# A change to a kernel

A Trainium2 kernel in Tile for eight cores. Each change is traced through the code before it is run; then its result is given, and at the end why.

## The inputs

From the reference program:

~~~python
D_MODEL = 1024
BATCH = 1
SEQ = 1024
DEPTH = 1
N_META = 16
SSD_HEAD_DIM = 64
SSD_INNER = D_MODEL
SSD_HEADS = SSD_INNER // SSD_HEAD_DIM
SSD_GROUPS = 2
SSD_STATE = 128
SSD_CONV = 4
CHUNK = 128
SB_HEAD_DIM = 64
SB_WIDTH = D_MODEL
SB_HEADS = SB_WIDTH // SB_HEAD_DIM
Q_BLOCK = 128
MIX_WIDTH = SSD_INNER + SB_WIDTH
D_FF = 256 * ((8 * D_MODEL // 3 + 255) // 256)
FFN_CONV = 3
EPS = 1e-6
XBC_WIDTH = SSD_INNER + 2 * SSD_GROUPS * SSD_STATE
OFF_Z = 0
OFF_XBC = OFF_Z + SSD_INNER
OFF_DT = OFF_XBC + XBC_WIDTH
OFF_Q = OFF_DT + SSD_HEADS
OFF_K = OFF_Q + SB_WIDTH
OFF_V = OFF_K + SB_WIDTH
IN_COLS = OFF_V + SB_WIDTH
kernel_name = "hymba_ssd_stickbreaking_convffn_layer"
_drawn_inputs = setup_float32
def setup_float32(seed: int = 0) -> dict:
    key = jax.random.key(0)
    ks = jax.random.split(key, 20)
    f32 = jnp.float32
    def gain(k, n):
        return 1.0 + 0.05 * jax.random.normal(k, (DEPTH, n), f32)
    dt0 = jnp.exp(jax.random.uniform(ks[5], (DEPTH, SSD_HEADS), f32,
                                     math.log(1e-3), math.log(1e-1)))
    dt_bias = dt0 + jnp.log(-jnp.expm1(-dt0))
    return {
        "x": jax.random.normal(ks[0], (BATCH, SEQ, D_MODEL), f32),
        "meta_tokens": jax.random.normal(ks[1], (N_META, D_MODEL), f32),
        "mix_pre_g": gain(ks[2], D_MODEL),
        "w_in": jax.random.normal(ks[3], (DEPTH, D_MODEL, IN_COLS), f32) * D_MODEL ** -0.5,
        "ssd_conv_w": jax.random.normal(ks[4], (DEPTH, SSD_CONV, XBC_WIDTH), f32) * SSD_CONV ** -0.5,
        "ssd_conv_b": 0.01 * jax.random.normal(ks[6], (DEPTH, XBC_WIDTH), f32),
        "ssd_dt_bias": dt_bias,
        "ssd_a_log": jnp.log(jax.random.uniform(ks[7], (DEPTH, SSD_HEADS), f32, 1.0, 16.0)),
        "ssd_d": 1.0 + 0.1 * jax.random.normal(ks[8], (DEPTH, SSD_HEADS), f32),
        "ssd_norm_g": gain(ks[9], SSD_INNER),
        "sb_norm_g": gain(ks[10], SB_WIDTH),
        "w_out": jax.random.normal(ks[11], (DEPTH, MIX_WIDTH, D_MODEL), f32) * MIX_WIDTH ** -0.5,
        "mix_post_g": gain(ks[12], D_MODEL),
        "ffn_pre_g": gain(ks[13], D_MODEL),
        "w_up": jax.random.normal(ks[14], (DEPTH, D_MODEL, 2 * D_FF), f32) * D_MODEL ** -0.5,
        "ffn_conv_w": jax.random.normal(ks[15], (DEPTH, FFN_CONV, D_FF), f32) * FFN_CONV ** -0.5,
        "ffn_conv_b": 0.01 * jax.random.normal(ks[16], (DEPTH, D_FF), f32),
        "w_down": jax.random.normal(ks[17], (DEPTH, D_FF, D_MODEL), f32) * D_FF ** -0.5,
        "ffn_post_g": gain(ks[18], D_MODEL),
    }
def setup_float32(seed=0):
    import zlib
    import numpy as np
    out = dict(_drawn_inputs(seed))
    spreads = {}
    factors = {'ssd_conv_b': 6.711, 'ffn_conv_b': 8.0}
    for name, (base, spread) in spreads.items():
        noise = np.random.default_rng([zlib.crc32(name.encode()), seed]).standard_normal(out[name].shape)
        drawn = base * np.exp(spread * noise) if base else spread * noise
        out[name] = __import__('jax').numpy.asarray(drawn.astype(out[name].dtype))
    for name, factor in factors.items():
        out[name] = (out[name] * factor).astype(out[name].dtype)
    return out
def setup_inputs():
    return {k: jnp.asarray(v).astype(jnp.bfloat16) for k, v in setup_float32(0).items()}
~~~

## The kernel

This version passes the check below.

~~~python
from concourse import bass, mybir
from concourse.replica_groups import get_cc_xor_peer_info
P = 128
L = 1040
LP = 1152
KT = 8
D = 1024
DFF = 2816
NM = DFF // 128
OFF_XBC = 1024
OFF_DT = OFF_XBC + 1536
OFF_Q = OFF_DT + 16
OFF_K = OFF_Q + 1024
OFF_V = OFF_K + 1024
EPS = 1e-6
W = 130
CH = [(0, 384), (384, 384), (768, 272)]
NJ = [3, 6, 9]
BF = mybir.dt.bfloat16
F32 = mybir.dt.float32
AF = mybir.ActivationFunctionType
OP = mybir.AluOpType
ET = mybir.EngineType
def input_shard_spec():
    eight = ("core_a", "core_b", "hbm")
    return {
        "x": (None, eight, None),
        "ssd_dt_bias": (None, eight),
        "ssd_a_log": (None, eight),
        "ssd_d": (None, eight),
    }
def kernel(tc, ins, outs):
    nc = tc.nc
    x, meta = ins["x"][0], ins["meta_tokens"][:, :]
    w_in = ins["w_in"][0].rearrange("(k p) c -> p k c", p=P)
    w_out_d = ins["w_out"][0].rearrange("(k p) c -> p k c", p=P)
    w_up_d = ins["w_up"][0].rearrange("(k p) c -> p k c", p=P)
    w_down_d = ins["w_down"][0].rearrange("(k p) c -> p k c", p=P)
    out = outs[0][0]
    V, S, G, T = nc.vector, nc.scalar, nc.gpsimd, nc.tensor
    ALL = [list(range(8))]
    ds = bass.ds
    pidt = nc.tensor.partition_id()
    pida = nc.scalar.partition_id()
    with (
        tc.sbuf_pool(name="cst", bufs=1) as cp,
        tc.psum_pool(name="ps", bufs=1) as pp,
    ):
        phase = [None]
        def after(inst):
            if phase[0] is not None:
                phase[0].__exit__(None, None, None)
                phase[0] = None
            if inst is not None:
                phase[0] = tc.issue_after(inst.ins)
                phase[0].__enter__()
        def pst(shape, dt=F32, name="t", tag="t", bufs=None):
            bufs = bufs or {"t": 3, "s": 3, "a": 2}[tag]
            return pp.tile(shape, dt, name=name, tag=tag, bufs=bufs, padded_shape=[P, 512] if dt == F32 else [P, 1024])
        def pst3(a, b, name, tag="t"):
            return pst([P, a * b], name=name, tag=tag)[:].rearrange("p (a b) -> p a b", b=b)
        def warm(n, tag="a"):
            t = pst([P, 512], name="warm", tag=tag)
            for _ in range(n):
                T.matmul(t[:], ones[:], wrm[:], start=True, stop=True)
        NR, NS = 6, 4
        slabs = [cp.tile([P, KT, 512], BF, name="slab", tag="slab", bufs=NS) for _ in range(NS)]
        def carve(i, off, n):
            return slabs[i][:].rearrange("p a b -> p (a b)")[:, off:off + n]
        xw = carve(3, 0, D)
        xm = carve(1, 0, D)[0:16, :]
        nc.sync.dma_start(out=xw, in_=x)
        nc.sync.dma_start(out=xm, in_=meta)
        pid = nc.sync.partition_id()
        ident = cp.tile([P, P], BF, name="ident")
        G.memset(ident[:], 1.0)
        G.affine_select(ident[:], ident[:], pattern=[[1, P]], base=0, channel_multiplier=-1,
                        compare_op=OP.is_equal, fill=0.0)
        prow1 = cp.tile([P, P], BF, name="prow1")
        prow2 = cp.tile([P, P], BF, name="prow2")
        V.memset(prow1[:], 0.0)
        V.memset(prow2[:], 0.0)
        prowc = cp.tile([16, P], BF, name="prowc")
        V.memset(prowc[:], 0.0)
        prowm = cp.tile([8, P], BF, name="prowm")
        S.dma_start(out=prowm[:], in_=ins["mix_pre_g"][0].rearrange("(k p) -> k p", p=P))
        triN = cp.tile([P, P], BF, name="triN")
        G.memset(triN[:], -8.0)
        G.affine_select(triN[:], triN[:], pattern=[[-1, P]], base=0, channel_multiplier=1,
                        compare_op=OP.is_ge, fill=0.0)
        onesN = cp.tile([P, P], BF, name="onesN")
        G.memset(onesN[:], -8.0)
        ones = cp.tile([P, P], BF, name="ones")
        G.memset(ones[:], 1.0)
        wrm = cp.tile([P, 512], BF, name="wrm")
        V.memset(wrm[:], 0.0)
        triU = cp.tile([P, P], BF, name="triU")
        G.memset(triU[:], 1.0)
        G.affine_select(triU[:], triU[:], pattern=[[1, P]], base=0, channel_multiplier=-1,
                        compare_op=OP.is_ge, fill=0.0)
        negm = cp.tile([P, P], BF, name="negm")
        V.memset(negm[:], 0.0)
        G.affine_select(negm[:], negm[:], pattern=[[1, P]], base=0, channel_multiplier=-1,
                        compare_op=OP.is_ge, fill=-1e30)
        nhalf = cp.tile([P, 16], F32, name="nhalf")
        G.memset(nhalf[:], -0.5)
        epsc = cp.tile([P, 1], F32, name="epsc")
        G.memset(epsc[:], EPS)
        wout = cp.tile([P, 16, D], BF, name="wout")
        pc1 = cp.tile([P, P], F32, name="pc1")
        pcc = cp.tile([P, 16], F32, name="pcc")
        pcm = cp.tile([P, 8], F32, name="pcm")
        pc2 = cp.tile([P, P], F32, name="pc2")
        send_sb = cp.tile([P, 8, W], BF, name="send_sb")
        send_ssd = cp.tile([P, 8, W], BF, name="send_ssd")
        recv_sb = cp.tile([P, 8, W], BF, name="recv_sb")
        recv_ssd = cp.tile([P, 8, W], BF, name="recv_ssd")
        r_ssd = cp.tile([P, W], F32, name="r_ssd")
        gmf = cp.tile([P, 8], F32, name="gmf")
        hT = cp.tile([P, KT, W], BF, name="hT")
        wup_t = {}
        def dep(q, on, cls=mybir.DependencyClass.Sync):
            tc.add_manual_dep(q.ins, on.ins.name, mybir.DependencyInfo(cls, mybir.DependencyReason.DATA), reason="order")
        def load_wup(pool, tag, bufs, m, gate=None):
            t = pool.tile([P, KT, 512], BF, name=tag, tag=tag, bufs=bufs)
            for o, base in ((0, 0), (256, DFF)):
                q = nc.sync.dma_start(out=t[:, :, o:o + 256], in_=w_up_d[:, :, base + m * 256:base + (m + 1) * 256])
                if gate is not None:
                    dep(q, gate)
            for e in range(2):
                wup_t[2 * m + e] = (t, e * 128)
        s1 = tc.sbuf_pool(name="s1", bufs=1, side="right")
        s1p = s1.__enter__()
        s2 = tc.sbuf_pool(name="s2", bufs=1)
        s2p = s2.__enter__()
        xs_ = carve(2, 1040, D)
        win = s1p.tile([P, KT, 898], BF, name="win")
        cq, ck, cv, cdt, cxs, cB, cC, cz = 0, 128, 256, 384, 386, 514, 642, 770
        def load_win(c, off, n=128):
            nc.sync.dma_start(out=win[:, :, c:c + n], in_=w_in[:, :, ds(off, n)])
        load_win(cq, pid * 128 + OFF_Q)
        load_win(ck, pid * 128 + OFF_K)
        cw_d = ins["ssd_conv_w"][0]
        cb_d = ins["ssd_conv_b"][:, :]
        for r, off in ((0, pid * 128), (1, (pid // 4) * 128 + 1024), (2, (pid // 4) * 128 + 1280)):
            nc.sync.dma_start(out=prowc[4 * r:4 * r + 4, :], in_=cw_d[:, ds(off, 128)])
            nc.sync.dma_start(out=prowc[12 + r:13 + r, :], in_=cb_d[:, ds(off, 128)])
        alog = s2p.tile([P, 2], BF, name="alog")
        dtb = s2p.tile([P, 2], BF, name="dtb")
        dsk = s2p.tile([P, 1], BF, name="dsk")
        gposts = {nt: cp.tile([P, D * nt // P], BF, name=f"gpost{nt}") for nt in (32,)}
        def tr_params(dst, src, on=None):
            n = src.shape[0]
            t = pst([P, n], BF, name="tp", tag="a")
            q = T.transpose(t[:], src[:], ident[0:n, 0:n])
            if on is not None:
                dep(q, on, mybir.DependencyClass.NoSync)
            V.tensor_copy(dst[:], t[:])
        tm_ = pst([P, 8], BF, name="tp")
        T.transpose(tm_[:], prowm[:], ident[0:8, 0:8])
        V.tensor_copy(pcm[:], tm_[:])
        xnT = s1p.tile([P, KT, LP + 4], BF, name="xnT")
        V.memset(xnT[:, :, 0:4], 0.0)
        V.memset(xnT[:, :, 4 + L:4 + LP], 0.0)
        bc_all = s1p.tile([P, 9, 536], BF, name="bc_all")
        qz = s2p.tile([P, 2, L], BF, name="qz")
        kT = s2p.tile([P, LP], BF, name="kT")
        vz = s2p.tile([P, 9, 4, 64], BF, name="vz")
        sp = [[s2p.tile([P, NJ[c], CH[c][1]], BF, name=f"sp{h}{c}") for c in range(3)] for h in range(2)]
        Ss = [[s2p.tile([P, NJ[c], CH[c][1]], BF, name=f"S{h}{c}") for c in range(3)] for h in range(2)]
        pre = carve(0, 0, L + 3)
        preq = carve(0, 1044, 528).rearrange("p (r c) -> p r c", r=2)
        snd = carve(0, 1572, 536)
        yb = carve(0, 2304, L)
        act3 = [carve(1, r * LP, LP) for r in range(3)]
        zr = carve(2, 0, L)
        Btok = carve(2, 1040, 1152).rearrange("p (c n) -> p c n", n=P)
        Xdd = carve(2, 2192, 1152).rearrange("p (c h d) -> p c h d", h=2, d=64)
        Xdtz = carve(3, 0, 2304).rearrange("p (c h d) -> p c h d", h=4, d=64)
        prev = carve(3, 2304, 1152).rearrange("p (c n) -> p c n", n=P)
        dtr = s2p.tile([P, 9, 2], F32, name="dtr")
        V.memset(qz[64:128, 0, :], 0.0)
        V.memset(qz[0:64, 1, :], 0.0)
        V.memset(vz[:, :, 1:3, :], 0.0)
        V.memset(pre[:, 0:3], 0.0)
        for r in range(3):
            V.memset(act3[r][:, L:LP], 0.0)
        for h in range(2):
            for c in range(3):
                for i in range(2):
                    G.memset(Ss[h][c][:, 3 * c + i, i * 128:(i + 1) * 128], 0.0)
        ss = s1p.tile([P, 9], F32, name="ss")
        rstd = s1p.tile([P, 9], F32, name="rstd")
        junk = carve(2, 2192, D)
        cacc = s1p.tile([P, L], BF, name="cacc")
        last_sp = []
        last_mm = []
        coll = tc.collective(replica_groups=ALL, shared_outs=[xnT[:, :, 20:1044], bc_all[:, 1:9, :], recv_ssd[:], recv_sb[:]], sems=7)
        cc = coll.__enter__()
        incs = []
        xms = carve(1, D, D)[0:16, :]
        junk2 = carve(0, 3072, D)
        pl0 = S.preload_act_table_set("natural_log_exp_and_others")
        last_r = []
        def norm(i, n, src, dst, on=None):
            q = S.activation(junk[0:n, 0:512], src[:, 0:512], AF.Square, scale=1.0 / 32, accum_out=ss[0:n, i:i + 1])
            dep(q, pl0, mybir.DependencyClass.NoSync)
            q2 = V.tensor_tensor_reduce(junk2[0:n, 0:512], src[:, 512:1024], src[:, 512:1024], 1.0 / D, EPS, OP.mult, OP.add,
                                   accum_out=ss[0:n, i + 2:i + 3])
            S.activation(ss[0:n, i:i + 1], ss[0:n, i:i + 1], AF.Ln, bias=ss[0:n, i + 2:i + 3])
            if on is not None:
                dep(q, last_r[-1], mybir.DependencyClass.NoSync)
                dep(q2, on, mybir.DependencyClass.NoSync)
            last_r.append(S.activation(rstd[0:n, i:i + 1], ss[0:n, i:i + 1], AF.Exp, scale=-0.5))
            for o in range(0, D, 512):
                V.tensor_scalar(dst[:, o:o + 512], src[:, o:o + 512], rstd[0:n, i:i + 1], None, op0=OP.mult)
        norm(0, P, xw, xs_)
        xmine = carve(0, 0, D).rearrange("p (k c) -> p k c", c=P)
        for h4 in range(4):
            t = pst([P, 256], name="tx", tag="a")
            for a in range(2):
                T.matmul(t[:, a * 128:(a + 1) * 128], xs_[:, (h4 * 2 + a) * 128:(h4 * 2 + a + 1) * 128], ident[:],
                         start=a == 0, stop=a == 1)
            sl = slice(h4 * 2, h4 * 2 + 2)
            gate = V.tensor_tensor(xmine[:, sl, :], t[:].rearrange("p (k c) -> p k c", c=P),
                                   pcm[:, sl].unsqueeze(2).to_broadcast([P, 2, P]), op=OP.mult)
            incs.append(cc.remote_dma_broadcast_einops(xnT[:, sl, 20:1044], xmine[:, sl, :], remote_sem=cc.sems[3 + h4],
                                                       repeat="R p k c -> S p k (R c)"))
        warm(6, "s")
        norm(1, 16, xm, xms, gate)
        dep(S.preload_act_table_set("softplus"), last_r[-1], mybir.DependencyClass.NoSync)
        for k0 in (0, 4):
            t = pst([P, 512], BF, name="th", tag="t")[:].rearrange("p (a b) -> p a b", b=P)
            for a in range(4):
                T.transpose(t[:, a, :], xw[:, (k0 + a) * 128:(k0 + a + 1) * 128], ident[:])
            V.tensor_copy(hT[:, k0:k0 + 4, 2:W], t)
        V.tensor_copy(snd[:, 520:536].rearrange("p (k c) -> p k c", c=2), hT[:, :, W - 2:W])
        def gated(**kw):
            q = nc.sync.dma_start(**kw)
            dep(q, gate)
            return q
        for c_, off, n in ((cB, (pid // 4) * 128 + (OFF_XBC + 1024), 128), (cC, (pid // 4) * 128 + (OFF_XBC + 1280), 128),
                           (cv, pid * 128 + OFF_V, 128), (cdt, pid * 2 + OFF_DT, 2),
                           (cxs, pid * 128 + OFF_XBC, 128), (cz, pid * 128, 128)):
            gated(out=win[:, :, c_:c_ + n], in_=w_in[:, :, ds(off, n)])
        gated(out=alog[:], in_=ins["ssd_a_log"][:, :].to_broadcast([P, 2]))
        gated(out=dtb[:], in_=ins["ssd_dt_bias"][:, :].to_broadcast([P, 2]))
        for h in range(2):
            gated(out=dsk[64 * h:64 * h + 64, :], in_=ins["ssd_d"][:, h:h + 1].to_broadcast([64, 1]))
        for i, nm in enumerate(["ssd_norm_g", "sb_norm_g", "mix_post_g", "ffn_pre_g"]):
            gated(out=prow1[8 * i + 8:8 * i + 16, :], in_=ins[nm][0].rearrange("(k p) -> k p", p=P))
        gated(out=prow2[0:66, :], in_=ins["ffn_conv_w"][0].rearrange("t (m p) -> (t m) p", p=P))
        gated(out=prow2[66:88, :], in_=ins["ffn_conv_b"][0].rearrange("(m p) -> m p", p=P))
        for nt in (32,):
            nw = D * nt // P
            for n in range(P // nt):
                gated(out=gposts[nt][nt * n:nt * n + nt, :], in_=ins["ffn_post_g"][:, n * nw:(n + 1) * nw].to_broadcast([nt, nw]))
        for h4 in range(4):
            cc.wait_inc(cc.sems[3 + h4], incs[h4], acquire=[xnT[:, h4 * 2:h4 * 2 + 2, 20:1044]])
        incs.clear()
        def proj(c, col):
            c0, cw = CH[c]
            t = pst([P, cw], name="tj")
            for k in range(KT):
                T.matmul(t[:], win[:, k, col:col + 128], xnT[:, k, 4 + c0:4 + c0 + cw], start=k == 0, stop=k == KT - 1)
            return t
        def scores(c):
            c0, cw = CH[c]
            for j in range(NJ[c] - 1, -1, -1):
                lo = max(0, j * 128 - c0)
                for h in range(2):
                    t = pst([P, cw], name="tz", tag="s")
                    last_mm.append(T.matmul(t[:, lo:cw], kT[:, j * 128:(j + 1) * 128], qz[:, h, c0 + lo:c0 + cw], start=True, stop=True))
                    last_sp.append(S.activation(sp[h][c][:, j, lo:cw], t[:, lo:cw], AF.Softplus, scale=0.125))
                    if j >= 3 * c:
                        n = min(128, cw - lo)
                        G.affine_select(sp[h][c][:, j, lo:lo + n], sp[h][c][:, j, lo:lo + n], pattern=[[1, n]],
                                        base=0, channel_multiplier=-1, compare_op=OP.is_gt, fill=0.0)
                    if j < NJ[c] - 1:
                        lo1 = max(0, (j + 1) * 128 - c0)
                        if j == NJ[c] - 2:
                            G.tensor_copy(Ss[h][c][:, j, lo1:cw], sp[h][c][:, j + 1, lo1:cw])
                        else:
                            V.tensor_tensor(Ss[h][c][:, j, lo1:cw], Ss[h][c][:, j + 1, lo1:cw],
                                            sp[h][c][:, j + 1, lo1:cw], op=OP.add)
        def conv(dst, src, n, r, E=V):
            for k in range(4):
                w = pcc[:, 4 * r + k:4 * r + k + 1]
                if k == 0:
                    E.tensor_scalar(dst, src[:, 0:n], w, None, op0=OP.mult)
                else:
                    q = E.scalar_tensor_tensor(dst, src[:, k:k + n], w, dst, op0=OP.mult, op1=OP.add)
            return q
        lastv = [None]
        def xsp(c):
            c0, cw = CH[c]
            t = proj(c, cxs)
            V.tensor_copy(pre[:, 3 + c0:3 + c0 + cw], t[:])
        def xsc(c):
            c0, cw = CH[c]
            lastv[0] = conv(cacc[:, c0:c0 + cw], pre[:, c0:c0 + cw + 3], cw, 0)
        bcg = []
        def bcq():
            r4 = pidt % 4
            for r, col in ((0, cB), (1, cC)):
                t = pst([P, 263], name="tbc")
                for k in range(KT):
                    T.matmul(t[:], win[:, k, col:col + 128], xnT[:, k, ds(r4 * 260 + 1, 263)], start=k == 0, stop=k == KT - 1)
                V.tensor_copy(preq[:, r, 0:263], t[:])
                bcg.append(None)
                bcg[-1] = conv(snd[:, r * 260:(r + 1) * 260], preq[:, r, :], 260, r + 1)
            incs.append(cc.remote_dma_broadcast_einops(bc_all[:, 1:9, :], snd, remote_sem=cc.sems[0], repeat="R p f -> S p R f"))
        def vdt(c):
            t = pst3(3, 130, "tv", "a")
            for a in range(3):
                for k in range(KT):
                    i = 3 * c + a
                    T.matmul(t[:, a, :], xnT[:, k, 4 + i * 128:4 + (i + 1) * 128], win[:, k, cv:cv + 130], start=k == 0, stop=k == KT - 1)
            V.tensor_copy(vz[:, 3 * c:3 * c + 3, 0:4:3, :], t[:, :, 0:128].rearrange("p a (h d) -> p a h d", h=2))
            V.tensor_tensor(dtr[:, 3 * c:3 * c + 3, :], t[:, :, 128:130], dtb[:].unsqueeze(1).to_broadcast([P, 3, 2]), op=OP.add)
        def resid():
            tr_params(pc1, prow1, last_mm[-1])
            tr_params(pc2, prow2, last_mm[-1])
            dep(G.memset(Xdtz[:, :, 1:3, :], 0.0), last_sp[-1], mybir.DependencyClass.NoSync)
        def meta_cols():
            t = pst([P, KT * 16], BF, name="txm", tag="a")[:].rearrange("p (k c) -> p k c", c=16)
            for k in range(KT):
                dep(T.transpose(t[:, k, :], xms[:, k * 128:(k + 1) * 128], ident[0:16, 0:16]), qmm[-1], mybir.DependencyClass.NoSync)
            V.tensor_tensor(xnT[:, :, 4:20], t, pcm[:].unsqueeze(2).to_broadcast([P, KT, 16]), op=OP.mult)
            t = pst([P, KT * 16], BF, name="thm", tag="a")[:].rearrange("p (k c) -> p k c", c=16)
            for k in range(KT):
                dep(T.transpose(t[:, k, :], xm[:, k * 128:(k + 1) * 128], ident[0:16, 0:16]), qmm[-1], mybir.DependencyClass.NoSync)
            V.tensor_copy(bc_all[:, 0, 520:536].rearrange("p (k c) -> p k c", c=2), t[:, :, 14:16])
        qkt = {}
        for i, (c, col) in enumerate(((1, cq), (1, ck), (2, cq), (2, ck), (0, cq), (0, ck))):
            qkt[c, col] = pst([P, CH[c][1]], name="tj", tag="s" if i < 3 else "t")
        qmm = []
        def qk(cs, ks):
            for c in cs:
                c0, cw = CH[c]
                for col in (cq, ck):
                    for k in ks:
                        qmm.append(T.matmul(qkt[c, col][:], win[:, k, col:col + 128], xnT[:, k, 4 + c0:4 + c0 + cw],
                                            start=k == 0, stop=k == KT - 1))
        qk((1, 2), (0, 1))
        qk((1, 2), (2, 3))
        meta_cols()
        qk((1, 2), (4, 5))
        qk((1, 2), (6, 7))
        qk((0,), range(KT))
        for c in (1, 2, 0):
            c0, cw = CH[c]
            t = qkt[c, cq]
            V.tensor_copy(qz[0:64, 0, c0:c0 + cw], t[0:64, :])
            S.activation(qz[64:128, 1, c0:c0 + cw], t[64:128, :], AF.Copy)
            t = qkt[c, ck]
            if c == 1:
                V.tensor_copy(kT[:, c0:c0 + cw], t[:])
            else:
                S.activation(kT[:, c0:c0 + cw], t[:], AF.Copy)
        V.memset(kT[:, L:LP], 0.0)
        scores(0)
        tr_params(pcc, prowc, last_mm[-1])
        bcq()
        scores(1)
        xsp(0)
        xsp(1)
        scores(2)
        xsp(2)
        for c in range(3):
            xsc(c)
        for k0 in (0, 4, 8, 12):
            dep(nc.sync.dma_start(out=wout[:, k0:k0 + 4, :], in_=w_out_d[:, k0:k0 + 4, :]), bcg[-1])
        pl = S.preload_act_table_set("silu_and_others")
        for q in last_sp:
            dep(pl, q, mybir.DependencyClass.NoSync)
        after(pl)
        silus = []
        g4 = pida // 4
        def bcs(r):
            silus.append(S.activation(act3[r][:, 0:L].rearrange("p (a b) -> p a b", b=260),
                                      bc_all[:, ds(g4 * 4 + 1, 4), (r - 1) * 260:r * 260], AF.Silu, bias=pcc[:, 12 + r:13 + r]))
        def zs(c):
            c0, cw = CH[c]
            q = S.activation(zr[:, c0:c0 + cw], proj(c, cz)[:], AF.Silu)
            dep(q, silus[1], mybir.DependencyClass.NoSync)
            silus.append(q)
        cc.wait_inc(cc.sems[0], incs[0], acquire=[bc_all[:, 1:9, :]])
        bcs(1)
        bcs(2)
        for c in range(3):
            zs(c)
        for c in range(3):
            vdt(c)
        for c0, cw in CH:
            q = S.activation(act3[0][:, c0:c0 + cw], cacc[:, c0:c0 + cw], AF.Silu, bias=pcc[:, 12:13])
            dep(q, silus[1], mybir.DependencyClass.NoSync)
            silus.append(q)
        resid()
        pl = S.preload_act_table_set("natural_log_exp_and_others")
        for q in silus:
            tc.add_manual_dep(pl.ins, q.ins.name,
                              mybir.DependencyInfo(mybir.DependencyClass.NoSync, mybir.DependencyReason.DATA),
                              reason="table order")
        after(pl)
        dep(S.activation(hT[:, :, 0:2], bc_all[:, ds(pida, 1), 520:536].rearrange("p o (k c) -> p (o k) c", c=2), AF.Copy),
            pl, mybir.DependencyClass.NoSync)
        s1.__exit__(None, None, None)
        f2 = tc.sbuf_pool(name="f2", bufs=1, side="right", reuse_waits="tile")
        f2p = f2.__enter__()
        mx = f2p.tile([P, KT, W], F32, name="mx")
        gs2 = f2p.tile([P, 2, KT, W], BF, name="gs2")
        gsa, sqa = gs2[:, 0], gs2[:, 1]
        for m in range(NR):
            load_wup(f2p, "wup", NR, m)
        ysb = s2p.tile([P, L], BF, name="ysb")
        gq = []
        def ssd_half():
            cc.wait_inc(cc.sems[1], inc_ssd, acquire=[recv_ssd[:]])
            for k in range(KT):
                q = V.tensor_scalar(gsa[:, k, :], recv_ssd[:, k, :], pc1[:, 8 + k:9 + k], None, op0=OP.mult)
            gq.append(q)
            V.tensor_tensor(sqa[:], recv_ssd[:], recv_ssd[:], op=OP.mult)
            G.tensor_tensor(gmf[:], pc1[:, 24:32], pc1[:, 32:40], op=OP.mult)
        MG = [(0, 3), (3, 3), (6, 2)]
        mpa = []
        def half(rv, kk, g, mps, on=None, a0=0, a1=3):
            m0, mn = MG[g]
            for a in range(a0, min(a1, mn)):
                for k in range(KT):
                    q = T.matmul(mps[g][:, a, :], wout[:, kk + k, (m0 + a) * 128:(m0 + a + 1) * 128], rv[:, k, :],
                             start=k == 0, stop=k == KT - 1)
                    if on is not None:
                        dep(q, on, mybir.DependencyClass.NoSync)
            return q
        def attention():
            for c in (2, 0, 1):
                c0, cw = CH[c]
                if c == 1:
                    ssd_half()
                acc_t = pst([P, cw], name=f"av{c}", tag="a")
                js = [0, 3, 4, 5, 1, 2] if c == 1 else list(range(NJ[c]))
                for j in js:
                    lo = max(0, j * 128 - c0)
                    lo1 = max(0, (j + 1) * 128 - c0)
                    for h in range(2):
                        t = pst([P, cw], name="tw", tag="s")
                        T.matmul(t[:, lo:cw], kT[:, j * 128:(j + 1) * 128], qz[:, h, c0 + lo:c0 + cw], start=True, stop=False)
                        last = j == NJ[c] - 1
                        T.matmul(t[:, lo:cw], triN[:], sp[h][c][:, j, lo:cw], start=False, stop=last)
                        if not last:
                            T.matmul(t[:, lo1:cw], onesN[:], Ss[h][c][:, j, lo1:cw], start=False, stop=True)
                        wt = s2p.tile([P, 384], BF, name="wt", tag="wt", bufs=4)
                        S.activation(wt[:, lo:cw], t[:, lo:cw], AF.Exp, scale=0.125)
                        if j >= 3 * c:
                            n = min(128, cw - lo)
                            G.affine_select(wt[:, lo:lo + n], wt[:, lo:lo + n], pattern=[[1, n]],
                                            base=0, channel_multiplier=-1, compare_op=OP.is_gt, fill=0.0)
                        if c == 1 and j == js[-1] and h == 1:
                            mpa.extend(pst3(mn, W, "mpa", "t") for _, mn in MG)
                            mq = half(gsa, 0, 0, mpa, None, 0, 1)
                        q = T.matmul(acc_t[:, lo:cw], vz[:, j, 2 * h:2 * h + 2, :].rearrange("p h d -> p (h d)"), wt[:, lo:cw],
                                 start=(j == 0 and h == 0), stop=(j == js[-1] and h == 1))
                        if c == 1 and j == js[-1] and h == 1:
                            dep(q, mq, mybir.DependencyClass.NoSync)
                        yield
                q = V.tensor_copy(ysb[:, c0:c0 + cw], acc_t[:]) if c == 1 else S.activation(ysb[:, c0:c0 + cw], acc_t[:], AF.Copy)
                if c == 1:
                    dep(q, gq[0], mybir.DependencyClass.NoSync)
        att = attention()
        def adv(n):
            for _ in range(n):
                next(att, None)
        xs, Bs, Cs = act3
        GR = [(0, 4), (4, 4), (8, 1)]
        xtk = {0: carve(2, 3344, 512), 4: carve(0, 3344, 512), 8: carve(3, 3968, 128)}
        xts = {}
        def early(g0, gn):
            t = pst([P, gn * 128], BF, name="tb")
            for a in range(gn):
                T.transpose(t[:, a * 128:(a + 1) * 128], Bs[:, (g0 + a) * 128:(g0 + a + 1) * 128], ident[:])
            V.tensor_copy(Btok[:, g0:g0 + gn, :], t[:].rearrange("p (a n) -> p a n", n=P))
            t = pst([P, gn * 128], BF, name="tx2")
            for a in range(gn):
                T.transpose(t[:, a * 128:(a + 1) * 128], xs[:, (g0 + a) * 128:(g0 + a + 1) * 128], ident[:])
            V.tensor_copy(xtk[g0], t[:])
            xts[g0] = xtk[g0].rearrange("p (a h d) -> p a h d", h=2, d=64)
        av = s2p.tile([P, 2], F32, name="aexp")
        S.activation(av[:], alog[:], AF.Exp)
        dts = s2p.tile([P, 9, 2], F32, name="dts")
        dte = s2p.tile([P, 9, 2], F32, name="dte")
        V.scalar_tensor_tensor(dte[:], dtr[:], -1.0, dtr[:], op0=OP.mult, op1=OP.max)
        S.activation(dte[:], dte[:], AF.Exp, scale=-1.0)
        early(*GR[0])
        S.activation(dte[:], dte[:], AF.Ln, bias=1.0)
        V.scalar_tensor_tensor(dts[:], dtr[:], 0.0, dte[:], op0=OP.max, op1=OP.add)
        dA = s2p.tile([P, 9, 2], F32, name="dA")
        V.scalar_tensor_tensor(dA[:], dts[:], -1.0, av[:].unsqueeze(1).to_broadcast([P, 9, 2]), op0=OP.mult, op1=OP.mult)
        hi = s2p.tile([P, 9, 2], BF, name="dAhi")
        lo_ = s2p.tile([P, 9, 2], BF, name="dAlo")
        V.tensor_copy(hi[:], dA[:])
        V.tensor_tensor(lo_[:], dA[:], hi[:], op=OP.subtract)
        early(*GR[1])
        early(*GR[2])
        hib = carve(0, 0, 1152).rearrange("p (c h d) -> p c h d", h=2, d=64)
        lob = carve(0, 1152, 1152).rearrange("p (c h d) -> p c h d", h=2, d=64)
        G.tensor_copy(hib, hi[:].unsqueeze(3).to_broadcast([P, 9, 2, 64]))
        G.tensor_copy(lob, lo_[:].unsqueeze(3).to_broadcast([P, 9, 2, 64]))
        t = pst([P, 36], name="tacs")
        f18 = lambda a: a[:].rearrange("p c h -> p (c h)")
        T.matmul(t[:, 0:18], triU[:], f18(hi), start=True, stop=False)
        T.matmul(t[:, 0:18], triU[:], f18(lo_), start=False, stop=True)
        T.matmul(t[:, 18:36], ones[:], f18(hi), start=True, stop=False)
        T.matmul(t[:, 18:36], ones[:], f18(lo_), start=False, stop=True)
        acs = s2p.tile([P, 36], F32, name="acs")
        V.tensor_copy(acs[:], t[:])
        nacs = s2p.tile([P, 18], F32, name="nacs")
        V.tensor_scalar(nacs[:], acs[:, 0:18], -1.0, None, op0=OP.mult)
        dec = s2p.tile([P, 18], F32, name="dec")
        V.tensor_tensor(dec[:], acs[:, 18:36], acs[:, 0:18], op=OP.subtract)
        S.activation(dec[:], dec[:], AF.Exp)
        cd = s2p.tile([P, 9, 2], F32, name="cd")
        S.activation(f18(cd), acs[:, 18:36], AF.Exp)
        sd = s2p.tile([P, 9, 2], F32, name="sd")
        V.tensor_tensor(f18(sd), f18(dts), dec[:], op=OP.mult)
        for g0, gn in GR:
            xt = xts[g0]
            V.tensor_tensor(Xdd[:, g0:g0 + gn, :, :], xt,
                            sd[:, g0:g0 + gn, :].unsqueeze(3).to_broadcast([P, gn, 2, 64]), op=OP.mult)
            G.tensor_tensor(Xdtz[:, g0:g0 + gn, 0:4:3, :], xt,
                            dts[:, g0:g0 + gn, :].unsqueeze(3).to_broadcast([P, gn, 2, 64]), op=OP.mult)
        adv(8)
        st = s2p.tile([P, 2, 2, 64], F32, name="st")
        stE = gs2[:].rearrange("p a k w -> p (a k w)")[:, 0:2048].bitcast(F32).rearrange("p (c n) -> p c n", n=P)
        V.memset(st[:, 0], 0.0)
        V.memset(prev[:, 0, :], 0.0)
        for g0 in (0, 4):
            t = pst([P, 512], name="tst")[:].rearrange("p (a n) -> p a n", n=P)
            for a in range(4):
                T.matmul(t[:, a, :], Btok[:, g0 + a, :], Xdd[:, g0 + a, :, :].rearrange("p h d -> p (h d)"), start=True, stop=True)
            S.activation(stE[:, g0:g0 + 4, :], t, AF.Copy)
            for a in range(4):
                c = g0 + a
                for h in range(2):
                    V.scalar_tensor_tensor(st[:, (c + 1) % 2, h, :], st[:, c % 2, h, :], cd[:, c, h:h + 1], stE[:, c, h * 64:h * 64 + 64],
                                           op0=OP.mult, op1=OP.add)
                G.tensor_copy(prev[:, c + 1, :], st[:, (c + 1) % 2].rearrange("p h d -> p (h d)"))
        ysd = yb
        diagD = s2p.tile([P, P], BF, name="diagD")
        dskf = s2p.tile([P, 1], F32, name="dskf")
        dep(V.tensor_copy(dskf[:], dsk[:]), lastv[0], mybir.DependencyClass.NoSync)
        V.tensor_scalar(diagD[:], ident[:], dskf[:], None, op0=OP.mult)
        for g0, gn in ((0, 4), (8, 1), (4, 4)):
            n = gn * 128 if g0 < 8 else 16
            t0 = g0 * 128
            LD = []
            ea = s2p.tile([P, 512], F32, name="ea", tag="ea", bufs=2)
            for h in range(2):
                t = pst([P, gn * 128], name="tab")
                for a in range(gn):
                    wd = min(128, n)
                    for q_, src in enumerate((hi, lo_)):
                        T.matmul(t[:, a * 128:a * 128 + wd], src[:, g0 + a, h:h + 1].to_broadcast([P, P]), triU[:, 0:wd],
                                 start=q_ == 0, stop=False)
                    T.matmul(t[:, a * 128:a * 128 + wd], ident[:], negm[:, 0:wd], start=False, stop=True)
                ld = s2p.tile([P, 4, P], BF, name="ld", tag="ld", bufs=2)
                wd = min(128, n)
                for a in range(gn):
                    c18 = (g0 + a) * 2 + h
                    S.activation(ld[:, a, 0:wd], t[:, a * 128:a * 128 + wd], AF.Exp, bias=nacs[:, c18:c18 + 1])
                    if a % 2:
                        adv(1)
                LD.append(ld)
            t = pst([P, gn * 128], name="tea")
            for a in range(gn):
                wd = min(128, n)
                for q_, src in enumerate((hib, lob)):
                    T.matmul(t[:, a * 128:a * 128 + wd], src[:, g0 + a, :, :].rearrange("p h d -> p (h d)"), triU[:, 0:wd],
                             start=q_ == 0, stop=q_ == 1)
            S.activation(ea[:, 0:n], t[:, 0:n], AF.Exp)
            t = pst([P, gn * 128], name="tcb")
            for a in range(gn):
                wd = min(128, n)
                T.matmul(t[:, a * 128:a * 128 + wd], Bs[:, (g0 + a) * 128:(g0 + a + 1) * 128],
                         Cs[:, (g0 + a) * 128:(g0 + a) * 128 + wd], start=True, stop=True)
            MM = []
            for h in range(2):
                m = carve((1, 3)[h], 3456, 512)
                V.tensor_tensor(m[:, 0:n], t[:, 0:n], LD[h][:].rearrange("p a n -> p (a n)")[:, 0:n], op=OP.mult)
                MM.append(m)
            ty = pst([P, gn * 128], name="tyd")
            to = pst([P, gn * 128], name="tyo")
            for a in range(gn):
                wd = min(128, n)
                sl = slice(a * 128, a * 128 + wd)
                for h in range(2):
                    T.matmul(ty[:, sl], Xdtz[:, g0 + a, 2 * h:2 * h + 2, :].rearrange("p h d -> p (h d)"), MM[h][:, sl],
                             start=h == 0, stop=False)
                T.matmul(ty[:, sl], diagD[:], xs[:, (g0 + a) * 128:(g0 + a) * 128 + wd], start=False, stop=True)
                T.matmul(to[:, sl], prev[:, g0 + a, :], Cs[:, (g0 + a) * 128:(g0 + a) * 128 + wd], start=True, stop=True)
            V.tensor_tensor(ea[:, 0:n], to[:, 0:n], ea[:, 0:n], op=OP.mult)
            V.tensor_tensor(ea[:, 0:n], ty[:, 0:n], ea[:, 0:n], op=OP.add)
            V.tensor_tensor(ysd[:, t0:t0 + n], ea[:, 0:n], zr[:, t0:t0 + n], op=OP.mult)
        def to_send(dst, y):
            V.tensor_copy(dst[:, :, 2:W], y[:, 16:L].rearrange("p (d c) -> p d c", c=128))
            V.tensor_copy(dst[:, :, 0:2], y[:, 14:14 + 1024].rearrange("p (d c) -> p d c", c=128)[:, :, 0:2])
        def a2a(i, recv, send):
            return cc.remote_dma_broadcast_einops(recv[:], send[:], remote_sem=cc.sems[i], rearrange="R p S c -> S p R c")
        to_send(send_ssd, ysd)
        inc_ssd = a2a(1, recv_ssd, send_ssd)
        csq = []
        def colsum(sq):
            t = pst([P, W], name="tss", tag="a")
            for k in range(KT):
                csq.append(T.matmul(t[:], ones[:], sq[:, k, :], start=k == 0, stop=k == KT - 1))
            return t
        def rstd(dst, t):
            tmp = cp.tile([P, W], F32, name="lnt")
            S.activation(tmp[:], t[:], AF.Ln, scale=1.0 / D, bias=epsc[:])
            S.activation(dst[:], tmp[:], AF.Exp, scale=-0.5)
            return tmp
        def bc3(r, n):
            return r[:].unsqueeze(1).to_broadcast([P, n, W])
        adv(99)
        to_send(send_sb, ysb[:])
        inc_sb = a2a(2, recv_sb, send_sb)
        s2.__exit__(None, None, None)
        f3 = tc.sbuf_pool(name="f3", bufs=1, reuse_waits="tile")
        f3p = f3.__enter__()
        r_sb = f3p.tile([P, W], F32, name="r_sb")
        gsb = f3p.tile([P, KT, W], BF, name="gsb")
        mpb = [pst3(mn, W, "mpb", "s") for _, mn in MG]
        half(gsa, 0, 0, mpa, None, 1)
        rstd(r_ssd, colsum(sqa))
        half(gsa, 0, 1, mpa)
        half(gsa, 0, 2, mpa)
        cc.wait_inc(cc.sems[2], inc_sb, acquire=[recv_sb[:]])
        coll.__exit__(None, None, None)
        for k in range(KT):
            if k < 4:
                q = V.tensor_scalar(gsb[:, k, :], recv_sb[:, k, :], pc1[:, 16 + k:17 + k], None, op0=OP.mult)
            else:
                S.activation(gsb[:, k, :], recv_sb[:, k, :], AF.Copy, scale=pc1[:, 16 + k:17 + k])
            first = q if k == 0 else first
        gb = q
        sqb = f3p.tile([P, KT, W], BF, name="sq", tag="sq", bufs=2)
        S.activation(sqb[:, 0:4, :], recv_sb[:, 0:4, :], AF.Square)
        V.tensor_tensor(sqb[:, 4:8, :], recv_sb[:, 4:8, :], recv_sb[:, 4:8, :], op=OP.mult)
        for g, (m0, mn) in enumerate(MG):
            dep(V.tensor_tensor(mx[:, m0:m0 + mn, :], mpa[g], bc3(r_ssd, mn), op=OP.mult), gb, mybir.DependencyClass.NoSync)
        hTf = recv_ssd
        G.tensor_tensor(hTf[:], hT[:], pc1[:, 32:40].unsqueeze(2).to_broadcast([P, KT, W]), op=OP.mult)
        for m in range(NR, NR + NS):
            load_wup(cp, "slab", NS, m, first)
        wdn = f3p.tile([P, NM, D], BF, name="wdn")
        for m0, mn in ((0, 8),):
            q = nc.sync.dma_start(out=wdn[:, m0:m0 + mn, :], in_=w_down_d[:, m0:m0 + mn, :])
            dep(q, first)
        r_mix = f3p.tile([P, W], F32, name="r_mix")
        rmb = f3p.tile([P, W], BF, name="rmb")
        mg = f3p.tile([P, KT, W], BF, name="mg")
        sqm = f3p.tile([P, KT, W], BF, name="sq", tag="sq", bufs=2)
        mgf = send_ssd
        mq = half(gsb, 8, 0, mpb, None, 0, 1)
        cs_ = colsum(sqb)
        for q in csq[-KT:]:
            dep(q, mq, mybir.DependencyClass.NoSync)
        rstd(r_sb, cs_)
        half(gsb, 8, 0, mpb, csq[-1], 1)
        half(gsb, 8, 1, mpb)
        half(gsb, 8, 2, mpb)
        tm = pst([P, W], name="tss", tag="a")
        NP = 2
        def pre_w(src, i, tag, dst=None):
            c0 = 2 * i
            t = pst([P, NP * (W - c0)], name="pre", tag=tag)[:].rearrange("p (a b) -> p a b", b=W - c0)
            for a in range(NP):
                wt_, e = wup_t[a]
                for k in range(KT):
                    T.matmul(t[:, a, :], wt_[:, k, 256 * i + e:256 * i + e + 128], src[:, k, c0:W],
                             start=k == 0, stop=k == KT - 1)
            (preh if dst is None else dst).append(t)
        preh = []
        for g, (m0, mn) in enumerate(MG):
            if g == 0:
                pre_w(hTf, 0, "a")
            elif g == 2:
                pre_w(hTf, 1, "t")
            sl = slice(m0, m0 + mn)
            mB = f3p.tile([P, 3, W], F32, name="g", tag="g", bufs=2)
            V.tensor_tensor(mB[:, 0:mn, :], mpb[g], bc3(r_sb, mn), op=OP.mult)
            madd = V.tensor_tensor(mx[:, sl, :], mx[:, sl, :], mB[:, 0:mn, :], op=OP.add)
            msq = S.activation(sqm[:, sl, :], mx[:, sl, :], AF.Square)
            for k in range(m0, m0 + mn):
                T.matmul(tm[:], ones[:], sqm[:, k, :], start=k == 0, stop=k == KT - 1)
            for k in range(m0, m0 + mn):
                (V if g == 2 else G).tensor_scalar(mgf[:, k, :], mx[:, k, :], gmf[:, k:k + 1], None, op0=OP.mult)
        for k in range(6, KT):
            G.tensor_scalar(mg[:, k, :], mx[:, k, :], pc1[:, 24 + k:25 + k], None, op0=OP.mult)
        prem = []
        pre_w(mgf, 0, "t", prem)
        pre_w(mgf, 1, "s", prem)
        lt = rstd(rmb, tm)
        q = S.activation(r_mix[:], lt[:], AF.Exp, scale=-0.5)
        for k in range(6):
            dep(S.activation(mg[:, k, :], mx[:, k, :], AF.Copy, scale=pc1[:, 24 + k:25 + k]), q, mybir.DependencyClass.NoSync)
        h2g = gsa
        for k0, kn in ((0, 2), (2, 2), (4, 4)):
            hs = h2g[:, k0:k0 + kn, :]
            V.tensor_tensor(hs, mgf[:, k0:k0 + kn, :], rmb[:].unsqueeze(1).to_broadcast([P, kn, W]), op=OP.mult)
            V.tensor_tensor(hs, hs, hTf[:, k0:k0 + kn, :], op=OP.add)
        sqf = f3p.tile([P, KT, W], BF, name="sq", tag="sq", bufs=2)
        for k0 in (0, 4):
            hs = mg[:, k0:k0 + 4, :]
            V.tensor_tensor(hs, hs, rmb[:].unsqueeze(1).to_broadcast([P, 4, W]), op=OP.mult)
            V.tensor_tensor(hs, hs, hT[:, k0:k0 + 4, :], op=OP.add)
            S.activation(sqf[:, k0:k0 + 4, :], hs, AF.Square)
        pgu = []
        pgt = f3p.tile([P, 520], F32, name="pgt")
        for i in range(2):
            c0 = 2 * i
            t = pgt[:, i * NP * W:i * NP * W + NP * (W - c0)].rearrange("p (a b) -> p a b", b=W - c0)
            V.tensor_tensor(t, prem[i], r_mix[:, c0:W].unsqueeze(1).to_broadcast([P, NP, W - c0]), op=OP.mult)
            V.tensor_tensor(t, t, preh[i], op=OP.add)
            pgu.append(t)
        h2 = mg
        for k in range(KT):
            G.tensor_tensor(mx[:, k, :], mx[:, k, :], r_mix[:], op=OP.mult)
            G.tensor_scalar(mx[:, k, :], mx[:, k, :], pc1[:, 24 + k:25 + k], None, op0=OP.mult)
            G.tensor_tensor(h2[:, k, :], mx[:, k, :], hT[:, k, :], op=OP.add)
        r_ffn = f3p.tile([P, W], F32, name="r_ffn")
        h2n = sqa
        after(None)
        gl = []
        ff = f3p.tile([P, NM, P], BF, name="ff")
        for m0 in [0] + list(range(NP, NM, 3)):
            mn = min(3, NM - m0) if m0 else NP
            raw = m0 < 8
            if m0 == 0:
                tg, tu = pgu
            else:
                tg = pst3(mn, W, "tg")
                tu = pst([P, mn * P], name="tu", tag="s")[:].rearrange("p (a b) -> p a b", b=P)
            if m0 == 2:
                load_wup(f2p, "wup", NR, 10)
                for q0, qn in ((8, 6), (14, 8)):
                    dep(nc.sync.dma_start(out=wdn[:, q0:q0 + qn, :], in_=w_down_d[:, q0:q0 + qn, :]), first)
            for tt, off in ((tg, 0), (tu, 256)) if m0 else ():
                c0 = off // 128
                for a in range(mn):
                    wt_, e = wup_t[m0 + a]
                    for k in range(KT):
                        T.matmul(tt[:, a, :], wt_[:, k, off + e:off + e + 128], (h2g if raw else h2n)[:, k, c0:W],
                                 start=k == 0, stop=k == KT - 1)
            if m0 == 0:
                lt = rstd(rmb, colsum(sqf))
                S.activation(r_ffn[:], lt[:], AF.Exp, scale=-0.5)
                V.tensor_tensor(h2n[:], h2g[:], rmb[:].unsqueeze(1).to_broadcast([P, KT, W]), op=OP.mult)
            if raw:
                g = f3p.tile([P, 3, W], F32, name="g", tag="g", bufs=2)
                V.tensor_tensor(g[:, 0:mn, :], tg, bc3(r_ffn, mn), op=OP.mult)
                u = f3p.tile([P, 3, P], BF, name="uu", tag="uu", bufs=1)
                V.tensor_tensor(u[:, 0:mn, :], tu, r_ffn[:, 2:W].unsqueeze(1).to_broadcast([P, mn, P]), op=OP.mult)
                uap = u[:, 0:mn, :]
            else:
                g, uap = tg, tu
            cv_ = f3p.tile([P, 3, P], F32, name="cv", tag="cv", bufs=2)
            ge = f3p.tile([P, 3, P], BF, name="ge", tag="ge", bufs=2)
            for a in range(mn):
                m = m0 + a
                S.activation(cv_[:, a, :], g[:, a, 0:128], AF.Identity, scale=pc2[:, m:m + 1], bias=pc2[:, 66 + m:67 + m])
                for k in (1, 2):
                    V.scalar_tensor_tensor(cv_[:, a, :], g[:, a, k:k + 128], pc2[:, 22 * k + m:22 * k + m + 1], cv_[:, a, :],
                                           op0=OP.mult, op1=OP.add)
                gl.append(S.activation(ge[:, a, :], cv_[:, a, :], AF.Gelu_apprx_tanh))
            V.tensor_tensor(ff[:, m0:m0 + mn, :], ge[:, 0:mn, :], uap, op=OP.mult)
        pre_t = S.preload_act_table_set("natural_log_exp_and_others")
        for q in gl:
            dep(pre_t, q, mybir.DependencyClass.NoSync)
        after(pre_t)
        tail = cp.tile([P, KT, 512], BF, name="slab", tag="slab", bufs=NS)
        tf = tail[:].rearrange("p a b -> p (a b)")
        identf = tf[:, 1024:1280].bitcast(F32)
        V.tensor_copy(identf, ident[:])
        pairs = tf[:, 1536:1792].bitcast(F32)
        pv = pairs.rearrange("p (n t) -> p n t", t=32)
        V.tensor_tensor(pv[:, 0, :], identf[:, 0:32], identf[:, 32:64], op=OP.add)
        for a in (2, 3):
            V.tensor_tensor(pv[:, 0, :], pv[:, 0, :], identf[:, a * 32:(a + 1) * 32], op=OP.add)
        for a in (1, 2, 3):
            V.tensor_copy(pv[:, a, :], pv[:, 0, :])
        PC = [(0, 32), (32, 32), (64, 32), (96, 32)]
        h2b, every = [], []
        nt, nq, nw, kq = 32, 4, 256, 2
        for p_, (t0, _) in enumerate(PC):
            t = pst([P, nw], BF, name="tr2")
            for k in [n * kq + a for a in range(kq) for n in range(nq)]:
                n = k // kq
                T.transpose(t[nt * n:nt * n + nt, (k % kq) * 128:(k % kq + 1) * 128], h2[:, k, 2 + t0:2 + t0 + nt], ident[:])
            hb = tf[:, p_ * nw:(p_ + 1) * nw]
            V.tensor_copy(hb, t[:])
            h2b.append(hb)
            every.append(f2p.tile([P, 8, 512], BF, name="wup", tag="wup", bufs=NR)[:, :, 0:nw])
        with tc.collective(replica_groups=ALL, shared_outs=[e[:, 1:8, :] for e in every], sems=4) as cc:
            tds = {}
            def down(p_, m0, m1):
                t0, nt = PC[p_]
                if m0 == 0:
                    tds[p_] = pst([P, nw], name="td", tag="a" if p_ < 2 else "s")
                for m in range(m0, m1):
                    for n in range(nq):
                        T.matmul(tds[p_][nt * n:nt * n + nt, :], ff[:, m, t0:t0 + nt], wdn[:, m, n * nw:(n + 1) * nw],
                                 start=m == 0, stop=m == NM - 1)
            down(0, 0, 17)
            down(1, 0, 17)
            down(0, 17, NM)
            down(1, 17, NM)
            for p_, (t0, nt) in enumerate(PC):
                td = tds[p_]
                if p_ == 0:
                    down(2, 0, 4)
                elif p_ == 1:
                    down(2, 4, 8)
                elif p_ == 2:
                    down(3, 0, 5)
                s2f = f3p.tile([P, 1], F32, name=f"s2f{p_}")
                jk = tf[:, 2048:2048 + nw]
                S.activation(jk, td[:], AF.Square, accum_out=s2f[:])
                tg_ = pgt[:, (p_ % 2) * nw:]
                V.tensor_tensor(tg_[:, 0:nw], td[:], gposts[nt][:], op=OP.mult)
                tp_ = pst([P, 1], name="tpair")
                T.matmul(tp_[:], pairs, s2f[:], start=True, stop=True)
                if p_ == 1:
                    down(2, 8, NM)
                elif p_ == 2:
                    down(3, 5, NM)
                rf = f3p.tile([P, 1], F32, name=f"rf{p_}")
                S.activation(rf[:], tp_[:], AF.Ln, scale=1.0 / D, bias=epsc[:])
                S.activation(rf[:], rf[:], AF.Exp, scale=-0.5)
                ob = every[p_][:, 0, :]
                V.scalar_tensor_tensor(ob, tg_[:, 0:nw], rf[:], h2b[p_], op0=OP.mult, op1=OP.add)
                after(None)
                dst = out.rearrange("(r t) (n c) -> n t r c", r=8, n=nq)[:, t0:t0 + nt]
                last_p = p_ == len(PC) - 1
                for arm in tc.SwitchCoreId([ET.Pool, ET.SP] + ([ET.Activation] if last_p else []), n=128):
                    rank = arm.logical % 8
                    def peer(r):
                        return get_cc_xor_peer_info(arm.logical - rank + r, r, node_id_4=arm.node_id_4)
                    if rank:
                        p0 = peer(rank)
                        cc.remote_dma(every[p_][:, rank, :], ob, remote_sem=cc.sems[p_], pid=p0.peer_pid,
                                      routing_id=p0.peer_routing_id, dma_engine_mask=p0.peer_dma_mask)
                    else:
                        if p_ == 0:
                            cc.wait_entry_barrier(synchronizes=[e[:, 1:8, :] for e in every])
                        r0 = 0
                        if last_p:
                            r0 = 1
                            for n in range(nq):
                                S.dma_start(out=dst[n][:, 0:1, :], in_=every[p_][nt * n:nt * n + nt, 0:1, :])
                        cc.wait_inc(cc.sems[p_], sum(peer(r).peer_dma_mask.bit_count() for r in range(1, 8)),
                                    acquire=[every[p_][:, 1:8, :]])
                        for n in range(nq):
                            qe = S if last_p and n % 2 else G if p_ == 2 else nc.sync
                            qe.dma_start(out=dst[n][:, r0:, :], in_=every[p_][nt * n:nt * n + nt, r0:, :])
        f3.__exit__(None, None, None)
        f2.__exit__(None, None, None)
~~~

## The check

Each version is built for the chip and then run in the instruction-level simulator with its race detector on. The run must end, and the outputs must be finite and agree with the reference within bounds. A version can fail by a data race, a semaphore race, a deadlock, NaN or inf, wrong values, a read of memory that it has not written, or a refusal by the build. The simulator fills memory that was never written with NaN and refuses most reads of bytes that still belong to an earlier tile. Tile gives a tile its slot at its first write; tiles of one tag take their slots in the order in which the code first writes them, while other ready work may be reordered; a deadlock over slots is found when the kernel is built.

## Change 1, to the kernel above

~~~diff
--- before.py
+++ after.py
@@ -561,8 +561,7 @@
                     wd = min(128, n)
                     for q_, src in enumerate((hi, lo_)):
                         T.matmul(t[:, a * 128:a * 128 + wd], src[:, g0 + a, h:h + 1].to_broadcast([P, P]), triU[:, 0:wd],
-                                 start=q_ == 0, stop=False)
-                    T.matmul(t[:, a * 128:a * 128 + wd], ident[:], negm[:, 0:wd], start=False, stop=True)
+                                 start=q_ == 0, stop=q_ == 1)
                 ld = s2p.tile([P, 4, P], BF, name="ld", tag="ld", bufs=2)
                 wd = min(128, n)
                 for a in range(gn):
@@ -570,6 +569,8 @@
                     S.activation(ld[:, a, 0:wd], t[:, a * 128:a * 128 + wd], AF.Exp, bias=nacs[:, c18:c18 + 1])
                     if a % 2:
                         adv(1)
+                G.affine_select(ld[:, 0:gn, 0:wd], ld[:, 0:gn, 0:wd], pattern=[[0, gn], [1, wd]],
+                                base=0, channel_multiplier=-1, compare_op=OP.is_ge, fill=0.0)
                 LD.append(ld)
             t = pst([P, gn * 128], name="tea")
             for a in range(gn):
~~~

### Trace

1. Hunk 1, in the `for g0, gn in ((0, 4), (8, 1), (4, 4))` loop: the third matmul into PSUM tile `tab` (tag "t"), which added `negm` through `ident`, is gone. The `lo_` matmul now carries `stop=q_ == 1`. Hunk 2: after the `AF.Exp` loop over `a`, one `G.affine_select` works in place on `ld[:, 0:gn, 0:wd]` (BF, SBUF, tag "ld", bufs 2) with pattern `[[0, gn], [1, wd]]` and fill 0.0. No semaphore, pool tag or tile shape changes.

2. Is the accumulation group still whole? For `a=0`, `hi` runs with start True, stop False, then `lo_` with start False, stop True. For `a=1` the start clears bits over the whole bank. The Trainium skill's PSUM page says such a start clears bits and not data, so the finished columns 0:128 keep their sums. `a=3` ends at column 512, which is exactly one bank. The last trip (g0=4) is the same, and the middle trip (g0=8, gn=1) fills only columns 0:16. The groups run one after another, so none is cut.

3. Does the new mask name the same elements? `negm` kept 0 where `l - s >= 0` (column l, partition s) and put -1e30 elsewhere. The new predicate is `0*a + l - s >= 0`, keeping l >= s in every block and writing 0 otherwise. For gn=4 the operand is 4 blocks of 128; for gn=1 it is 1 block of 16, with partitions 16 to 127 all zero. The selection matches.

4. Legality and ordering: the operand is SBUF, so GpSimd stays out of PSUM. The output is BF, as in `G.affine_select(wt[...])`. ScalarE writes `ld[:, a, 0:wd]`, Pool rewrites it, and VectorE reads `LD[h][:]...[:, 0:n]` into `m`. All go through one Tile-tracked tile, so Tile orders them. The reader takes n=512 columns, or 16 in the middle trip, all written by the activations.

5. Can Pool's queue close a cycle? The `adv(1)` calls put `wt` selects ahead of the new select. Each needs an Exp on ScalarE issued earlier in code order, and the new one needs the four `ld` Exps, also earlier. The PE consumers come later. Two `ld` slots hold h=0 and h=1; the next group's first write waits for VectorE reads that do not depend on that write. No cycle appears.

6. What does Exp now see for l < s? `t` holds the sum of `dA` over k <= l, called acs[l], and the bias is `nacs`, -acs[s]. `dA = dts * -1 * av` is negative, so acs falls with the index. For l >= s the argument is at most about 0. For l < s it is acs[l] - acs[s], which is positive: the sum of dt*A from l+1 to s. At s=127, l=0 that is 127 terms. Earlier, -1e30 sat in the argument before Exp; now nothing bounds it.

7. How large is it? `ssd_a_log` gives A uniform in 1 to 16. `ssd_dt_bias` inverts softplus of dt0, log-uniform in 1e-3 to 1e-1. The projected part has a spread near 1, since normed x meets `w_in` scaled by `D_MODEL ** -0.5`, which lifts the mean of dt to roughly 1.5 times dt0. fp32 exp overflows above about 88.7. That needs 127 * 1.5 * dt0 * A > 88.7, or dt0 * A above about 0.46. With A=12 this is dt0 above 0.039, about a fifth of draws; averaged over A it is near one head in eight. Among 16 heads on eight cores, about two should pass, though the draw itself cannot be seen. In such a head the activation writes +inf to `ld`, since bf16 shares fp32's range.

8. Does the inf spread? The new select replaces each l < s entry by 0 rather than multiplying it, and the retained entries are at most about 1. So `MM` and `ysd` would be finite. The inf nevertheless stands in `ld` between the activation and the select: an inf on the way. Whether the simulator stops on it at the activation is not shown by the printed lines.

9. Remaining places: `negm` is now written but never read, which is harmless. `tea` and `tcb` are untouched.

10. Weighing: masks, groups, order and slots hold. The one fault is unmasked Exp overflowing above the diagonal in a fast-decay head, met at an early chunk group. The forecast is an inf on the way. The alternative is a pass, if no draw is large enough or if only final outputs are tested; then the select's fill closes the matter.

Verdict before the run: it produces NaN or inf (chance of passing: 38 in 100).

### Result

The version produced NaN or inf.

~~~text
concourse.bass_interp.WorkerFailure: Worker process crashed during simulation: 2 (exit code 1), 3 (exit code 1), 5 (exit code 1)
Worker 2 raised bass_rust.NonfiniteError: dt.float32@tab_969_set:[[512, 128], [1, 128]]_acted has 207 nonfinite elements, 1.263427734375%
(The other workers' errors are in this exception's `raised`, and on stderr.)
~~~

## Trying a fix

Steps 6 to 8 found this fault. The message's `tab` access, 128 partitions by 128 columns, is one block of a four-block group; 207 nonfinite values are 1.263 percent of its 16384. Worker 2 stops in Exp, before the select. The argument needs a bound at 0 without a mask matmul.

~~~diff
--- before.py
+++ after.py
@@ -565,7 +565,10 @@
                 ld = s2p.tile([P, 4, P], BF, name="ld", tag="ld", bufs=2)
                 wd = min(128, n)
+                tb3 = t[:].rearrange("p (a n) -> p a n", n=P)[:, :, 0:wd]
+                nb3 = nacs[:].rearrange("p (c h) -> p c h", h=2)[:, g0:g0 + gn, h:h + 1].to_broadcast([P, gn, wd])
+                V.scalar_tensor_tensor(tb3, tb3, -1.0, nb3, op0=OP.mult, op1=OP.max)
                 for a in range(gn):
                     c18 = (g0 + a) * 2 + h
-                    S.activation(ld[:, a, 0:wd], t[:, a * 128:a * 128 + wd], AF.Exp, bias=nacs[:, c18:c18 + 1])
+                    S.activation(ld[:, a, 0:wd], t[:, a * 128:a * 128 + wd], AF.Exp, scale=-1.0, bias=nacs[:, c18:c18 + 1])
                     if a % 2:
                         adv(1)
~~~

VectorE leaves max(-acs[l], -acs[s]) in `t`; Exp with scale -1.0 and bias `nacs` sees min(acs[l], acs[s]) - acs[s], never above 0. For l >= s the value is unchanged, and the select clears the rest. No tile or slot is added, only one in-place fp32 PSUM write per head and group, three groups by two heads. The remaining risks are the broadcast operand's form and the select's zero-step pattern, which the first fault may have hidden. Chance of passing: 84 in 100.

The patched version passed the check.

The run confirms that the broadcast operand, the in-place PSUM write and the zero-step select build and give right values; it was not run on a chip. The patch cures the fault: Exp's argument stays at or below 0, and the mask stays on Pool without the PE matmul. It adds a VectorE pass that the Exps of each head and group wait for. `negm` is still built, though no matmul reads it.

## Why change 1 failed

The deciding rule comes from the message: a nonfinite activation result stops the run, even where a later select would overwrite it. Before the change, the `negm` matmul protected these lines by putting about -1e30 into the argument before Exp.

On a chip only the checker objects, because the select replaces those elements by 0 before `V.tensor_tensor(m[:, 0:n], ...)` reads `ld` (not run).

The trace in hindsight. The forecast was right. Steps 6 and 7 decided it. Step 7's "about two should pass" may be too low: workers 2, 3 and 5 crashed, and each core holds its own two heads, so at least three heads overflow if workers 3 and 5, whose errors are not printed, failed as worker 2 did. Step 9's `negm` "is now written but never read" is false: `G.affine_select(negm[:], negm[:], ...)` still reads it, and only the matmul read is gone. Step 5's "the four `ld` Exps" is one in the gn=1 trip; its conclusion stands. Step 8's open doubt, whether the simulator stops at the activation, is settled: it does. Step 10's "early chunk group" is a guess that the message does not confirm. The patched version's pass bears out the analysis of the mask and the slots in steps 3 and 5.

To carry over. When a mask moves from before an Exp to after it, work out from the input ranges whether Exp stays finite at the masked elements, and bound the argument where it may not: in this simulator a nonfinite activation result fails the run even if a later select overwrites it.
